# A change to a kernel

A Trainium2 kernel in Tile for eight cores. Each change is traced through the code before it is run; then its result is given, and at the end why.

## The inputs

From the reference program:

~~~python
D_MODEL = 1024
BATCH = 1
SEQ = 512
DEPTH = 1
MIX_WIDTH = 256
CONV_K = 3
GMLP_GROUPS = 4
GMLP_CHUNK = 128
HEAD_DIM = 64
SB_HEADS = MIX_WIDTH // HEAD_DIM
FOX_HEADS = MIX_WIDTH // HEAD_DIM
Q_BLOCK = 128
N_BRANCH = 4
FFN_HIDDEN = -(-8 * D_MODEL // (3 * 256)) * 256
EPS = 1e-6
IN_SPLIT_SIZES = (MIX_WIDTH, MIX_WIDTH, MIX_WIDTH, 2 * MIX_WIDTH, MIX_WIDTH, MIX_WIDTH, MIX_WIDTH,
                  MIX_WIDTH, MIX_WIDTH, MIX_WIDTH, FOX_HEADS, N_BRANCH * D_MODEL)
N_IN = sum(IN_SPLIT_SIZES)
kernel_name = 'hybrid_gated_conv_gmlp_stickbreak_fox'
_drawn_inputs = setup_float32
def setup_float32(seed: int = 0) -> dict:
    key = jax.random.key(0)
    ks = jax.random.split(key, 16)
    f32 = jnp.float32
    nrm = lambda k, shape: jax.random.normal(k, shape, f32)
    return {
        'x': nrm(ks[0], (BATCH, SEQ, D_MODEL)),
        'norm_mix_g': 1.0 + 0.05 * nrm(ks[1], (DEPTH, D_MODEL)),
        'w_in': nrm(ks[2], (DEPTH, D_MODEL, N_IN)) * D_MODEL ** -0.5,
        'w_conv': nrm(ks[3], (DEPTH, CONV_K, MIX_WIDTH)) * CONV_K ** -0.5,
        'w_spatial': nrm(ks[4], (DEPTH, GMLP_GROUPS, GMLP_CHUNK, GMLP_CHUNK)) * GMLP_CHUNK ** -0.5,
        'b_spatial': 1.0 + 0.1 * nrm(ks[5], (DEPTH, GMLP_GROUPS, GMLP_CHUNK)),
        'gmlp_ln_g': 1.0 + 0.05 * nrm(ks[6], (DEPTH, MIX_WIDTH)),
        'gmlp_ln_b': 0.02 * nrm(ks[7], (DEPTH, MIX_WIDTH)),
        'fox_q_norm_g': 1.0 + 0.05 * nrm(ks[8], (DEPTH, HEAD_DIM)),
        'fox_k_norm_g': 1.0 + 0.05 * nrm(ks[9], (DEPTH, HEAD_DIM)),
        'fox_forget_b': 2.0 + 0.5 * nrm(ks[10], (DEPTH, FOX_HEADS)),
        'w_branch': nrm(ks[11], (DEPTH, N_BRANCH, MIX_WIDTH, D_MODEL)) * MIX_WIDTH ** -0.5,
        'w_out': nrm(ks[12], (DEPTH, D_MODEL, D_MODEL)) * D_MODEL ** -0.5,
        'norm_ffn_g': 1.0 + 0.05 * nrm(ks[13], (DEPTH, D_MODEL)),
        'w_ffn_in': nrm(ks[14], (DEPTH, D_MODEL, 2 * FFN_HIDDEN)) * D_MODEL ** -0.5,
        'w_ffn_out': nrm(ks[15], (DEPTH, FFN_HIDDEN, D_MODEL)) * FFN_HIDDEN ** -0.5,
    }
def setup_float32(seed=0):
    import zlib
    import numpy as np
    out = dict(_drawn_inputs(seed))
    spreads = {}
    factors = {'gmlp_ln_g': 5.007,
     'gmlp_ln_b': 8.0,
     'fox_q_norm_g': 8.0,
     'fox_k_norm_g': 7.116,
     'b_spatial': 2.746,
     'norm_ffn_g': 2.722}
    for name, (base, spread) in spreads.items():
        noise = np.random.default_rng([zlib.crc32(name.encode()), seed]).standard_normal(out[name].shape)
        drawn = base * np.exp(spread * noise) if base else spread * noise
        out[name] = __import__('jax').numpy.asarray(drawn.astype(out[name].dtype))
    for name, factor in factors.items():
        out[name] = (out[name] * factor).astype(out[name].dtype)
    return out
def setup_inputs():
    return {k: jnp.asarray(v).astype(jnp.bfloat16) for k, v in setup_float32(0).items()}
~~~

## The kernel

This version passes the check below.

~~~python
import ml_dtypes
import numpy as np
import concourse.bass as bass
from concourse import mybir
from concourse.libnrt import PhysicalAddress
from concourse.replica_groups import get_dma_mask_from_physical, logical_to_physical_core_id
ALL = ("core_a", "core_b", "hbm")
PAIR = ("core_a", "core_b")
BF = mybir.dt.bfloat16
F32 = mybir.dt.float32
SL = BF
ACT = mybir.ActivationFunctionType
OP = mybir.AluOpType
AX = mybir.AxisListType
ET = mybir.EngineType
P = 128
NIN = 6916
HID = 2816
EPS = 1e-6
NEG = -1e30
def input_shard_spec():
    return {
        "w_conv": (None, None, ALL),
        "w_spatial": (None, PAIR, None, None),
        "b_spatial": (None, PAIR, None),
        "gmlp_ln_g": (None, ALL),
        "gmlp_ln_b": (None, ALL),
        "fox_forget_b": (None, PAIR),
        "w_branch": (None, None, None, ALL),
        "w_out": (None, None, ALL),
        "norm_ffn_g": (None, ALL),
        "w_ffn_out": (None, None, ALL),
    }
def _masks():
    p = np.arange(P)[:, None]
    j = np.arange(P)[None, :]
    masks = np.zeros((2, P, 1536), np.float32)
    for s in range(2):
        slot = (s, 3 - s)
        col = 0
        for kb in range(4):
            for a in range(2):
                if kb >= 2 and a == 0:
                    continue
                masks[s, :, col:col + P] = np.where(kb * P + p < slot[a] * P + j, 0.0, NEG)
                col += P
        for a, n in ((0, 2), (1, 4)):
            for kb in range(n):
                masks[s, :, col:col + P] = np.where(kb * P + j <= slot[a] * P + p, 0.0, NEG)
                col += P
    return masks.astype(ml_dtypes.bfloat16)
def kernel(tc, ins, outs):
    nc = tc.nc
    out = outs[0]
    mask_d = nc.inline_tensor(_masks(), name="mask_tab")
    pid_s = nc.sync.partition_id()
    pid_a = nc.scalar.partition_id()
    pid_v = nc.vector.partition_id()
    V_, S_, G_, T_ = nc.vector, nc.scalar, nc.gpsimd, nc.tensor
    with (
        tc.sbuf_pool(name="sb", bufs=1) as sb,
        tc.psum_pool(name="ps", bufs=1) as ps,
    ):
        def st(shape, dt, name):
            return sb.tile(shape, dt, name=name)
        def pt(shape, dt, name, bank):
            return ps.tile(shape, dt, name=name, tag=f"bank{bank}", bufs=1)
        def mm(o, l, r, start=False, stop=False):
            T_.matmul(out=o, lhsT=l, rhs=r, start=start, stop=stop, skip_group_check=True)
        r_st = st([P, 8, 8], F32, "r_st")
        r_cv = st([P, 8, P], BF, "r_cv")
        r_gm = st([P, 8, P], BF, "r_gm")
        V2 = st([P, 4, P], BF, "V2")
        r_y = st([P, 8, 256], BF, "r_y")
        r_mg = [st([P, 8, P], BF, "r_mga"), st([P, 8, P], BF, "r_mgb"), st([P, 8, 256], BF, "r_mg1")]
        r_h = [st([P, 8, 256], BF, f"r_h{i}") for i in range(2)]
        r_ss = [st([P, 8, 2], F32, f"r_ss{i}") for i in range(2)]
        r_hid = [[st([P, 8, 256], BF, f"r_hid{i}_0"), st([P, 8, 256], BF, f"r_hid{i}_1"), st([P, 4, 384], BF, f"r_hid{i}_2")] for i in range(2)]
        r_o = [st([P, 8, P], BF, f"r_o{i}") for i in range(4)]
        shared = [r_st, V2, r_cv, r_gm, r_y, *r_mg, *r_h, *r_ss, *r_hid[0], *r_hid[1], *r_o]
        with (
            tc.collective(replica_groups=[list(range(8))], shared_outs=[t[:] for t in shared], sems=len(shared) + 2) as cc,
            tc.manual_schedule(engines={ET.PE, ET.Activation, ET.DVE, ET.Pool, ET.SP}),
        ):
            sems = {id(t): s for t, s in zip(shared, cc.sems)}
            sem_hb, sem_own = cc.sems[len(shared):]
            def send(dst, src, pattern="R p f -> S p R f", sem=None, **kw):
                sem = sem or sems[id(dst)]
                inc = cc.remote_dma_broadcast_einops(dst[:], src, remote_sem=sem, repeat=pattern, **kw)
                cc.wait_inc(sem, inc, acquire=[dst[:]])
            def first_engines(mask, n):
                bits = [1 << b for b in range(mask.bit_length()) if mask >> b & 1]
                assert len(bits) >= n
                return sum(bits[:n])
            def route(arm, to):
                phys = [logical_to_physical_core_id(arm.logical - arm.logical % 8 + q) for q in (arm.logical % 8, to)]
                pa = PhysicalAddress.from_phys(phys[1])
                return {"pid": pa.pnc, "routing_id": pa.rid, "dma_engine_mask": first_engines(get_dma_mask_from_physical(*phys), 8), "local_sem": sem_own}
            def gather0(dst, src):
                sem = sems[id(dst)]
                S_.copy(out=dst[:, 0, :], in_=src)
                for arm in tc.SwitchCoreId([ET.Pool], n=128):
                    r = arm.logical % 8
                    if r == 0:
                        cc.wait_inc(sem, 7 * 8, acquire=[dst[:]])
                    else:
                        cc.remote_dma(dst[:, r, :], src, remote_sem=sem, **route(arm, 0))
                        cc.wait_inc(sem_own, 8, acquire_for_writing=[src])
            vq = st([P, 2, P], BF, "vq")
            def place_v():
                V2f = V2[:].rearrange("p c d -> p (c d)")
                S_.copy(out=V2f[:, bass.ds(s_a, P)], in_=vq[:, 0, :])
                S_.copy(out=V2f[:, bass.ds(384 - s_a, P)], in_=vq[:, 1, :])
            def swap_v():
                S_.copy(out=vq[:], in_=tk1[0][:])
                for arm in tc.SwitchCoreId([ET.Pool], n=128):
                    r = arm.logical % 8
                    for a in range(2):
                        c = r % 2 if a == 0 else 3 - r % 2
                        cc.remote_dma(V2[:, c, :], vq[:, a, :], remote_sem=sems[id(V2)], **route(arm, r ^ 1))
                cc.wait_inc(sem_own, 16, acquire_for_writing=[vq[:]])
                cc.wait_inc(sems[id(V2)], 16, acquire=[V2[:]])
            ROWS = {"pattern": "R (i a) f -> S (R i) a f", "sizes": {"a": 8}}
            dma = nc.sync.dma_start
            x = ins["x"][0]
            w_in = ins["w_in"][0].rearrange("(k p) n -> p k n", p=P)
            xt = [st([P, 1024], BF, f"x{c}") for c in range(4)]
            Wqk = st([P, 8, 128], BF, "Wqk")
            Wt = st([P, 8, 256], BF, "Wt")
            Wu = st([P, 8, 66], BF, "Wu")
            Wc = st([P, 8, 96], BF, "Wc")
            Wg = st([P, 8, 4, P], BF, "Wg")
            h64 = (pid_s // 2) * 64
            r32 = pid_s * 32
            def ldx(c):
                dma(out=xt[c][:], in_=x[c * P:(c + 1) * P, :])
            def ldw(t, c0, off, n):
                dma(out=t[:, :, c0:c0 + n], in_=w_in[:, :, bass.ds(off, n)])
            def ldg(n):
                dma(out=Wg[:, :, n, :], in_=w_in[:, :, bass.ds(pid_s * P + (2820 + 1024 * n), P)])
            def ld(shape, name, src):
                t = st(shape, BF, name)
                dma(out=t[:], in_=src)
                return t
            nmg = st([8, P], BF, "nmg")
            hold = {BF: st([1, 2], BF, "holdb"), F32: st([1, 2], F32, "holdf")}
            def after(t):
                dma(out=hold[t.dtype][:], in_=t[0:1, 0:2])
            for i in range(2):
                dma(out=xt[0][:, 512 * i:512 * i + 512], in_=x[0:P, 512 * i:512 * i + 512])
            ldx(1)
            dma(out=nmg[:], in_=ins["norm_mix_g"][0].rearrange("(k p) -> k p", p=P))
            ldx(2)
            ldx(3)
            ldw(Wqk, 64, h64 + 1536, 64)
            ldw(Wt, 64, h64 + 2304, 64)
            ldw(Wu, 64, pid_s // 2 + 2816, 1)
            ldw(Wu, 32, r32 + 1024, 32)
            ldw(Wu, 0, r32 + 768, 32)
            ldw(Wqk, 0, h64 + 1280, 64)
            ldw(Wt, 0, h64 + 2048, 64)
            mask = st([P, 1536], BF, "mask")
            mrow = mask_d[bass.ds(pid_s % 2, 1), :, :].rearrange("o p f -> p (o f)")
            dma(out=mask[:, 0:768], in_=mrow[:, 0:768])
            bfg = ld([P, 1], "bfg", ins["fox_forget_b"][:, :].partition_broadcast(P))
            qg = ld([64, 1], "qg", ins["fox_q_norm_g"][:, :].rearrange("o t -> t o"))
            wconv = ld([32, 3], "wconv", ins["w_conv"][0].rearrange("k c -> c k"))
            kg = ld([64, 1], "kg", ins["fox_k_norm_g"][:, :].rearrange("o t -> t o"))
            for i, j in ((2, 0), (3, 3)):
                ldw(Wt, 64 * i, h64 + (1792 + 256 * j), 64)
            dma(out=mask[:, 768:1536], in_=mrow[:, 768:1536])
            for i in range(3):
                ldw(Wc, 32 * i, r32 + 256 * i, 32)
            ldg(0)
            wsp = ld([P, P], "wsp", ins["w_spatial"][0, 0])
            lng = ld([P, 32], "lng", ins["gmlp_ln_g"][:, :].partition_broadcast(P))
            lnb = ld([P, 32], "lnb", ins["gmlp_ln_b"][:, :].partition_broadcast(P))
            ldg(1)
            bsp = ld([P, P], "bsp", ins["b_spatial"][0].partition_broadcast(P))
            gff = ld([P, 1], "gff", ins["norm_ffn_g"][:, :].rearrange("o t -> t o"))
            ident = st([P, P], BF, "ident")
            ones = st([P, P], BF, "ones")
            nones = st([P, P], BF, "nones")
            negtri = st([P, P], BF, "negtri")
            tri = st([P, P], BF, "tri")
            ident2 = st([P, P], BF, "ident2")
            nhalf = st([P, 8], F32, "nhalf")
            wrm = st([P, 512], BF, "wrm")
            def sel(o, i, op, base, cm, step):
                G_.affine_select(out=o, in_=i, compare_op=op, fill=0.0, base=base, pattern=[[step, P]], channel_multiplier=cm)
            G_.memset(ones[:], 1.0)
            V_.memset(wrm[:], 0.0)
            sel(ident[:], ones[:], OP.is_equal, 0, 1, -1)
            G_.memset(nhalf[:], -0.5)
            G_.memset(nones[:], -1.0)
            sel(negtri[:], nones[:], OP.is_ge, 0, 1, -1)
            sel(tri[:], ones[:], OP.is_ge, 0, -1, 1)
            qfT = st([66, 256], BF, "qfT")
            qgf = st([66, 1], F32, "qgf")
            G_.memset(qgf[64:66, :], 1.0)
            xh = [st([P, 8, 258], BF, f"xh{i}") for i in range(2)]
            xq = st([P, 8, 256], BF, "xq")
            G_.memset(xh[0][:, :, 0:2], 0.0)
            def xn(c, n=P):
                return xh[c // 2][:, :, 2 + c % 2 * P + P - n:2 + c % 2 * P + P]
            xc = st([P, 130], F32, "xc")
            kgf = st([66, 1], F32, "kgf")
            G_.memset(kgf[64:66, :], 1.0)
            def warm(n):
                wps = pt([P, 512], F32, "wps", 0)
                for _ in range(n):
                    mm(wps[:], wrm[:, 0:P], wrm[:], True, True)
            warm(8)
            kT = st([66, 512], BF, "kT")
            qT = st([66, 256], BF, "qT")
            V_.memset(kT[64:66, :], 0.0)
            V_.memset(qT[64:66, :], 0.0)
            junk = st([1, 4], F32, "junk")
            s_a = (pid_a % 2) * P
            s_v = (pid_v % 2) * P
            V_.tensor_copy(out=junk[:, 2:3], in_=wrm[0:1, bass.ds(s_v, 1)])
            S_.activation(out=junk[:, 1:2], in_=wrm[0:1, 0:1], func=ACT.Softplus)
            S_.copy(out=junk[:, 0:1], in_=wrm[0:1, bass.ds(s_a, 1)])
            ssx = st([P, 4], F32, "ssx")
            msx = st([P, 5], F32, "msx")
            rsx = st([P, 4], F32, "rsx")
            xs = [st([P, 1024], BF, f"xs{c}") for c in range(4)]
            ssy = st([P, 2], F32, "ssy")
            for c in range(4):
                sq = sb.tile([P, 1024], BF, name="sqx", bufs=2)
                w = 512 if c < 2 else 1024
                S_.activation(out=sq[:, 0:w], in_=xt[c][:, 0:w], func=ACT.Square, accum_out=ssx[:, c:c + 1])
                if c < 2:
                    sqy = sb.tile([P, 512], BF, name="sqy", bufs=2)
                    V_.scalar_tensor_tensor(out=sqy[:], in0=xt[c][:, 512:1024], scalar=1.0, in1=xt[c][:, 512:1024], op0=OP.mult, op1=OP.mult, accum_out=ssy[:, c:c + 1])
                if c == 0:
                    G_.tensor_scalar(out=msx[:, 4:5], in0=ssx[:, 0:1], scalar1=1024 * EPS, scalar2=None, op0=OP.add)
                    V_.tensor_tensor(out=msx[:, 0:1], in0=msx[:, 4:5], in1=ssy[:, 0:1], op=OP.add)
                elif c == 1:
                    G_.tensor_scalar(out=msx[:, c:c + 1], in0=ssx[:, c:c + 1], scalar1=ssy[:, c:c + 1], scalar2=1024 * EPS, op0=OP.add, op1=OP.add)
                else:
                    G_.tensor_scalar(out=msx[:, c:c + 1], in0=ssx[:, c:c + 1], scalar1=1024 * EPS, scalar2=None, op0=OP.add)
                G_.tensor_tensor(out=rsx[:, c:c + 1], in0=msx[:, c:c + 1], in1=nhalf[:, 0:1], op=OP.pow)
            Wup = st([P, 8, 2, 16], BF, "Wup")
            Wcp = st([P, 3, 8, 2, 16], BF, "Wcp")
            idp = st([32, 2, 16], BF, "idp")
            def perm(o, i):
                G_.tensor_copy(out=o, in_=i)
            tps = [None] * 4
            ND = 6
            def xscale(c):
                (G_ if c == 3 else V_).tensor_scalar(out=xs[c][:], in0=xt[c][:], scalar1=rsx[:, c:c + 1], scalar2=32.0, op0=OP.mult, op1=OP.mult)
            def tp(c):
                tps[c] = (pt([P, ND, P], BF, f"tpd{c}", 1 + c % 2), pt([P, 8 - ND, P], BF, f"tpa{c}", 5 + 2 * (c % 2)))
                for k in range(8):
                    o = tps[c][0][:, k, :] if k < ND else tps[c][1][:, k - ND, :]
                    T_.transpose(out=o, in_=xs[c][:, k * P:(k + 1) * P], identity=ident[:])
            def evac(c):
                V_.tensor_tensor(out=xn(c)[:, 0:ND, :], in0=tps[c][0][:], in1=gmx[:, 0:ND].unsqueeze(2).to_broadcast([P, ND, P]), op=OP.mult)
                for k in range(ND, 8):
                    S_.activation(out=xn(c)[:, k, :], in_=tps[c][1][:, k - ND, :], func=ACT.Copy, scale=gmx[:, k:k + 1])
            qk = [pt([P, 256], F32, "qk0", 3), pt([P, 256], F32, "qk1", 4)]
            uvc = pt([P, 267], F32, "uvc", 6)
            uvf = uvc[:, 0:264].rearrange("p (b e) -> p b e", e=33)
            def chunk(c):
                return lambda k: xn(c)[:, k, :]
            def query(a):
                return lambda k: xq[:, k, a * P:(a + 1) * P]
            def g1(o, *halves):
                for k in range(8):
                    for n, (w, r) in enumerate(halves):
                        mm(o[64 * n:64 * n + 64, :], Wqk[:, k, 64 * w:64 * w + 64], r(k), k == 0, k == 7)
            def gu(c):
                for k in range(8):
                    mm(uvf[:, 4 + c, :], xn(c)[:, k, :], Wu[:, k, 32:65], k == 0, k == 7)
            def gut():
                for k in range(8):
                    for c in range(4):
                        mm(uvf[32 * c:32 * c + 32, 0:4, 0:32], Wup[:, k].rearrange("p a i -> p (a i)"), xn(c)[:, k, :].rearrange("p (a b) -> p a b", a=4), k == 0, k == 7)
            tk0 = [None, None]
            tk1 = [None]
            def g2(a):
                tk1[0] = tk1[0] or pt([P, 2, 128], F32, "tk1", 2)
                for k in range(8):
                    mm(tk1[0][:, a, :], xq[:, k, a * P:(a + 1) * P], Wt[:, k, P:256], k == 0, k == 7)
            def gf(i, j, w, l):
                tk0[i] = tk0[i] or pt([P, 3, 64], F32, f"tk0{i}", i)
                for k in range(8):
                    mm(tk0[i][:, j, :], l(k), Wt[:, k, 64 * w:64 * w + 64], k == 0, k == 7)
            gmp = pt([P, 8], BF, "gmp", 4)
            T_.transpose(out=gmp[:], in_=nmg[:], identity=ident[0:8, 0:8])
            gmx = st([P, 8], F32, "gmx")
            V_.tensor_copy(out=gmx[:], in_=gmp[:])
            xscale(0)
            tp(0)
            xscale(1)
            warm(1)
            evac(0)
            tp(1)
            gf(0, 0, 1, chunk(0))
            xscale(2)
            evac(1)
            tp(2)
            gf(0, 1, 1, chunk(1))
            xscale(3)
            evac(2)
            S_.copy(out=xq[:, :, 0:P], in_=xh[0][:, :, bass.ds(2 + s_a, P)])
            gu(0)
            tp(3)
            g1(qk[0][:, 0:P], (1, chunk(0)), (1, chunk(1)))
            gu(1)
            G_.tensor_copy(out=xh[1][:, :, 0:2], in_=xh[0][:, :, 256:258])
            perm(Wup[:], Wu[:, :, 0:32].rearrange("p k (i a) -> p k a i", a=2))
            perm(idp[:], ident[0:32, 0:32].rearrange("p (i a) -> p a i", a=2))
            nbf = st([P, 1], F32, "nbf")
            G_.tensor_scalar(out=nbf[:], in0=bfg[:], scalar1=-1.0, scalar2=None, op0=OP.mult)
            G_.tensor_scalar(out=qgf[0:64, :], in0=qg[:], scalar1=1.0, scalar2=None, op0=OP.mult)
            G_.tensor_scalar(out=kgf[0:64, :], in0=kg[:], scalar1=8.0, scalar2=None, op0=OP.mult)
            gf(0, 2, 1, chunk(2))
            gu(2)
            evac(3)
            V_.tensor_copy(out=xq[:, :, P:256], in_=xh[1][:, :, bass.ds(130 - s_v, P)])
            V_.tensor_copy(out=kT[0:64, 0:P], in_=qk[0][0:64, 0:P])
            sqf = st([P, 6, 64], F32, "sqf")
            ssf = st([P, 6], F32, "ssf")
            msf = st([P, 6], F32, "msf")
            rsf = st([P, 6], F32, "rsf")
            kn = st([P, 4, 66], BF, "kn")
            qn = st([P, 2, 66], BF, "qn")
            G_.memset(qn[:, :, 64:66], 1.0)
            def fnorm(i):
                j = slice(3 * i, 3 * i + 3)
                S_.activation(out=sqf[:, j, :], in_=tk0[i][:], func=ACT.Square)
                V_.tensor_reduce(out=ssf[:, j], in_=sqf[:, j, :], axis=AX.X, op=OP.add)
                V_.tensor_scalar(out=msf[:, j], in0=ssf[:, j], scalar1=64 * EPS, scalar2=None, op0=OP.add)
                G_.tensor_tensor(out=rsf[:, j], in0=msf[:, j], in1=nhalf[:, 0:3], op=OP.pow)
            def fscale(o, i, j, n):
                V_.tensor_tensor(out=o, in0=tk0[i][:, j:j + n, :], in1=rsf[:, 3 * i + j:3 * i + j + n].unsqueeze(2).to_broadcast([P, n, 64]), op=OP.mult)
            gu(3)
            gf(1, 0, 1, chunk(3))
            gut()
            for c in range(4):
                mm(uvc[32 * c:32 * c + 32, 264:267], idp[:].rearrange("p a i -> p (a i)"), wconv[:], True)
            fnorm(0)
            spf = st([P, 4], F32, "spf")
            sph = st([P, 2, 4], BF, "sph")
            uv = st([P, 8, 32], F32, "uv")
            usq = st([P, 8, 32], F32, "usq")
            S_.activation(out=spf[:].unsqueeze(2), in_=uvf[:, 4:8, 32:33], func=ACT.Softplus, bias=nbf[:], scale=-1.0)
            V_.tensor_copy(out=sph[:, 0, :], in_=spf[:])
            V_.tensor_tensor(out=sph[:, 1, :], in0=spf[:], in1=sph[:, 0, :], op=OP.subtract)
            wcf = st([P, 3], F32, "wcf")
            S_.copy(out=wcf[:], in_=uvc[:, 264:267])
            S_.copy(out=uv[:], in_=uvf[:, :, 0:32])
            S_.activation(out=usq[:], in_=uvf[:, :, 0:32], func=ACT.Square)
            g1(qk[0][:, P:256], (0, query(0)), (1, chunk(2)))
            g1(qk[1][:, 0:P], (0, query(1)), (1, chunk(3)))
            S_.mul(out=qT[0:64, 0:P], in_=qk[0][0:64, P:256], mul=0.125)
            V_.tensor_copy(out=kT[0:64, P:384], in_=qk[0][64:128, :])
            S_.mul(out=qT[0:64, P:256], in_=qk[1][0:64, 0:P], mul=0.125)
            V_.tensor_copy(out=kT[0:64, 384:512], in_=qk[1][64:128, 0:P])
            V_.scalar_tensor_tensor(out=usq[:], in0=usq[:], scalar=1.0 / 0.044715, in1=uv[:], op0=OP.add, op1=OP.mult)
            gf(1, 1, 0, query(0))
            gf(1, 2, 0, query(1))
            fnorm(1)
            Z = [pt([P, 512], F32, "z0", 5), pt([P, 256], F32, "z1", 7)]
            zv = [Z[0][:, 0:256], Z[0][:, 256:512], Z[1][:, 0:128], Z[1][:, 128:256]]
            mm(Z[0][:, 0:128], ident[:], mask[:, 0:128], True)
            mm(Z[0][:, 256:384], ident[:], mask[:, 256:384])
            mm(Z[1][:], ident[:], mask[:, 512:768], True)
            for kb in range(4):
                mm(zv[kb], kT[:, kb * P:(kb + 1) * P], qT[:, :] if kb < 2 else qT[:, 128:256], False, True)
            spb = st([P, 768], BF, "spb")
            S_.activation(out=spb[:, 0:512], in_=Z[0][:], func=ACT.Softplus)
            S_.activation(out=spb[:, 512:768], in_=Z[1][:], func=ACT.Softplus)
            S_.activation(out=junk[:, 3:4], in_=wrm[0:1, 0:1], func=ACT.Exp)
            Cp = pt([P, 4], F32, "Cp", 3)
            for hl in range(2):
                mm(Cp[:, 0:4], tri[:], sph[:, hl, :], hl == 0)
            for c in range(3):
                for hl in range(2):
                    mm(Cp[:, c + 1:4], ones[:], sph[:, hl, c:c + 1].to_broadcast([P, 3 - c]), False, c == 2 and hl == 1)
            for j in range(3):
                perm(Wcp[:, j], Wc[:, :, 32 * j:32 * j + 32].rearrange("p k (i a) -> p k a i", a=2))
            wsm = st([P, P], BF, "wsm")
            G_.affine_select(out=wsm[:], in_=wsp[:], compare_op=OP.is_ge, fill=0.0, base=0, pattern=[[-1, P]], channel_multiplier=1)
            Cf = st([P, 4], F32, "Cf")
            V_.tensor_copy(out=Cf[:], in_=Cp[:])
            V_.tensor_copy(out=kn[:, :, 64:65], in_=Cf[:, 0:4].unsqueeze(2))
            V_.tensor_tensor(out=kn[:, :, 65:66], in0=Cf[:, 0:4].unsqueeze(2), in1=kn[:, :, 64:65], op=OP.subtract)
            fscale(kn[:, 0:3, 0:64], 0, 0, 3)
            fscale(qn[:, :, 0:64], 1, 1, 2)
            fscale(kn[:, 3:4, 0:64], 1, 0, 1)
            kfT = st([66, 512], BF, "kfT")
            kp = [None, None]
            def ktrans(i):
                kp[i] = pt([66, 256], BF, f"kp{i}", 3 + i)
                for c in range(2):
                    T_.transpose(out=kp[i][:, c * P:(c + 1) * P], in_=kn[:, 2 * i + c, :], identity=ident[:])
            g2(0)
            sv = [spb[:, 0:256], spb[:, 256:512], spb[:, 512:640], spb[:, 640:768]]
            for kb in range(4):
                mm(zv[kb], negtri[:], sv[kb], False, True)
            mm(zv[0], nones[:], sv[1], False, True)
            for o, i in ((0, 2), (0, 3), (1, 2), (1, 3)):
                mm(zv[o][:, 128:256], nones[:], sv[i], False, True)
            mm(zv[2], nones[:], sv[3], False, True)
            ktrans(0)
            S_.activation(out=kfT[:, 0:256], in_=kp[0][:], func=ACT.Copy, scale=kgf[:])
            qp = pt([66, 256], BF, "qp", 0)
            for a in range(2):
                T_.transpose(out=qp[:, a * P:(a + 1) * P], in_=qn[:, a, :], identity=ident[:])
            ktrans(1)
            V_.tensor_scalar(out=qfT[:], in0=qp[:], scalar1=qgf[:], scalar2=None, op0=OP.mult)
            V_.tensor_scalar(out=kfT[:, 256:512], in0=kp[1][:], scalar1=kgf[:], scalar2=None, op0=OP.mult)
            ge2 = st([P, 8, 32], F32, "ge2")
            gl = st([P, 8, 32], F32, "gl")
            vst = st([P, 2, 4], F32, "vst")
            vsq = st([P, 4, 32], F32, "vsq")
            wsb = st([P, 768], BF, "wsb")
            L = [None, None]
            pr = [st([P, 256], BF, "pr0"), st([P, 512], BF, "pr1")]
            mx = st([P, 2], F32, "mx")
            sm = st([P, 2], F32, "sm")
            ri = st([P, 2], F32, "ri")
            def flogits(a, bank):
                n = 256 * (a + 1)
                L[a] = pt([P, n], F32, f"l{a}", bank)
                mm(L[a][:, n - 256:n], ident[:], mask[:, 768 + 512 * a:1024 + 512 * a], True)
                mm(L[a][:], qfT[:, a * P:(a + 1) * P], kfT[:, 0:n], False, True)
            vstf = vst[:].rearrange("p a c -> p (a c)")
            def fmax(a):
                V_.tensor_reduce(out=mx[:, a:a + 1], in_=L[a][:], axis=AX.X, op=OP.max, negate=True)
            def fexp(a):
                S_.activation(out=pr[a][:], in_=L[a][:], func=ACT.Exp, bias=mx[:, a:a + 1], accum_out=sm[:, a:a + 1])
            def fdiv(a):
                V_.reciprocal(out=ri[:, a:a + 1], in_=sm[:, a:a + 1])
                V_.tensor_scalar(out=pr[a][:], in0=pr[a][:], scalar1=ri[:, a:a + 1], scalar2=None, op0=OP.mult)
            wsT = st([P, P], BF, "wsT")
            PT = st([P, 6, P], BF, "PT")
            cc_ = st([P, 130], F32, "cc_")
            cva = st([P, P], F32, "cva")
            y = st([P, 256], BF, "y")
            ygT = st([P, P], BF, "ygT")
            ycv = st([P, P], BF, "ycv")
            gt = [st([P, 512], BF, f"gt{n}") for n in range(4)]
            gp = [[None] * 4 for _ in range(2)]
            def gate_mm(n, i, bank, ks=range(8)):
                if ks[0] == 0:
                    gp[i][n] = pt([P, 256], F32, "gp", bank)
                for k in ks:
                    mm(gp[i][n][:], Wg[:, k, n, :], xh[i][:, k, 2:258], k == 0, k == 7)
            def gate_act(n, i):
                S_.activation(out=gt[n][:, 256 * i:256 * i + 256], in_=gp[i][n][:], func=ACT.Tanh, scale=0.5)
            g2(1)
            flogits(0, 6)
            flogits(1, 3)
            swap_v()
            S_.activation(out=ge2[:], in_=usq[:], func=ACT.Tanh, scale=0.7978845608028654 * 0.044715)
            fmax(0)
            fmax(1)
            fexp(0)
            V_.scalar_tensor_tensor(out=gl[:, 4:8, :], in0=ge2[:, 4:8, :], scalar=1.0, in1=uv[:, 4:8, :], op0=OP.add, op1=OP.mult)
            G_.tensor_tensor(out=vsq[:], in0=gl[:, 4:8, :], in1=gl[:, 4:8, :], op=OP.mult)
            S_.activation(out=wsb[:, 0:512], in_=Z[0][:], func=ACT.Exp)
            V_.tensor_reduce(out=vst[:, 0, :], in_=gl[:, 4:8, :], axis=AX.X, op=OP.add)
            fexp(1)
            fdiv(0)
            V_.tensor_reduce(out=vst[:, 1, :], in_=vsq[:], axis=AX.X, op=OP.add)
            send(r_st, vstf)
            S_.activation(out=wsb[:, 512:768], in_=Z[1][:], func=ACT.Exp)
            V_.scalar_tensor_tensor(out=gl[:, 0:4, :], in0=ge2[:, 0:4, :], scalar=1.0, in1=uv[:, 0:4, :], op0=OP.add, op1=OP.mult)
            fdiv(1)
            PTa = pt([P, 3, P], BF, "PTa", 5)
            cvc = pt([P, 130], F32, "cvc", 0)
            cvx = pt([P, 130], F32, "cvx", 1)
            cvb = pt([P, P], F32, "cvb", 4)
            def cproj(o, j, n):
                for k in range(8):
                    for c in range(4):
                        mm(o[32 * c:32 * c + 32, :], Wcp[:, j, k].rearrange("p a i -> p (a i)"), xn(c, n)[:, k, :], k == 0, k == 7)
            cproj(cvx[:], 2, 130)
            cproj(cvc[:], 1, 130)
            cproj(cvb[:], 0, 128)
            gate_mm(0, 0, 2, range(4))
            S_.copy(out=cc_[:], in_=cvc[:])
            place_v()
            V_.tensor_tensor(out=xc[:], in0=cvx[:], in1=cc_[:], op=OP.mult)
            vs8 = st([P, 8], F32, "vs8")
            mu = st([P, 4], F32, "mu")
            mu2 = st([P, 4], F32, "mu2")
            var = st([P, 4], F32, "var")
            rsv = st([P, 4], F32, "rsv")
            vn = st([P, 4, 32], F32, "vn")
            vnb = st([P, 4, 32], BF, "vnb")
            bc = [P, 4, 32]
            T_.transpose(out=PTa[:, 2, :], in_=wsm[:], identity=ident[:])
            for kb in range(2):
                T_.transpose(out=PTa[:, kb, :], in_=pr[0][:, kb * P:(kb + 1) * P], identity=ident[:])
            PTb = pt([P, 4, P], BF, "PTb", 3)
            for kb in range(4):
                T_.transpose(out=PTb[:, kb, :], in_=pr[1][:, kb * P:(kb + 1) * P], identity=ident[:])
            S_.copy(out=PT[:, 0:2, :], in_=PTa[:, 0:2, :])
            V_.tensor_copy(out=PT[:, 2:6, :], in_=PTb[:])
            S_.mul(out=cva[:], in_=xc[:, 0:128], mul=wcf[:, 0:1])
            S_.copy(out=wsT[:], in_=PTa[:, 2, :])
            V_.scalar_tensor_tensor(out=cva[:], in0=xc[:, 1:129], scalar=wcf[:, 1:2], in1=cva[:], op0=OP.mult, op1=OP.add)
            V_.scalar_tensor_tensor(out=cva[:], in0=xc[:, 2:130], scalar=wcf[:, 2:3], in1=cva[:], op0=OP.mult, op1=OP.add)
            V_.tensor_reduce(out=vs8[:], in_=r_st[:].rearrange("p r c -> p c r"), axis=AX.X, op=OP.add)
            V_.tensor_scalar(out=mu[:], in0=vs8[:, 0:4], scalar1=1.0 / 256, scalar2=None, op0=OP.mult)
            V_.scalar_tensor_tensor(out=mu2[:], in0=vs8[:, 0:4], scalar=1.0 / 65536, in1=vs8[:, 0:4], op0=OP.mult, op1=OP.mult)
            V_.scalar_tensor_tensor(out=var[:], in0=vs8[:, 4:8], scalar=1.0 / 256, in1=mu2[:], op0=OP.mult, op1=OP.subtract)
            V_.tensor_scalar(out=var[:], in0=var[:], scalar1=0.0, scalar2=4 * EPS, op0=OP.max, op1=OP.add)
            G_.tensor_tensor(out=rsv[:], in0=var[:], in1=nhalf[:, 0:4], op=OP.pow)
            gate_mm(0, 0, 2, range(4, 8))
            wv = [wsb[:, 0:256], wsb[:, 256:512], wsb[:, 512:640], wsb[:, 640:768]]
            ysb_p = pt([P, 256], F32, "ysb_p", 7)
            yfx_p = pt([P, 256], F32, "yfx_p", 6)
            for kb in range(4):
                sl = slice(0, 256) if kb < 2 else slice(128, 256)
                mm(ysb_p[0:64, sl], V2[:, kb, 0:64], wv[kb], kb == 0, kb == 3)
                mm(yfx_p[64:128, sl], V2[:, kb, 64:128], PT[:, kb:kb + 3:2, :] if kb < 2 else PT[:, kb + 2, :], kb == 0, kb == 3)
            gate_act(0, 0)
            S_.copy(out=y[0:64, :], in_=ysb_p[0:64, :])
            V_.tensor_copy(out=y[64:128, :], in_=yfx_p[64:128, :])
            send(r_y, y[:])
            V_.tensor_tensor(out=vn[:], in0=gl[:, 4:8, :], in1=mu[:].unsqueeze(2).to_broadcast(bc), op=OP.subtract)
            V_.tensor_tensor(out=vn[:], in0=vn[:], in1=lng[:].unsqueeze(1).to_broadcast(bc), op=OP.mult)
            V_.tensor_tensor(out=vn[:], in0=vn[:], in1=rsv[:].unsqueeze(2).to_broadcast(bc), op=OP.mult)
            V_.tensor_tensor(out=vnb[:].rearrange("p c (a i) -> p c i a", a=2), in0=vn[:].rearrange("p c (i a) -> p c i a", a=2),
                             in1=lnb[:].rearrange("p (i a) -> p i a", a=2).unsqueeze(1).to_broadcast([P, 4, 16, 2]), op=OP.add)
            V_.tensor_tensor(out=ycv[:], in0=cva[:], in1=cvb[:], op=OP.mult)
            send(r_cv, ycv[:], "R (q i) f -> S (R i) q f", sizes={"q": 8})
            gate_mm(1, 0, 0, range(4))
            mxp = pt([P, P], F32, "mxp", 3)
            mm(mxp[:], ident[:], bsp[:], True)
            mm(mxp[:], vnb[:].rearrange("p c e -> p (c e)"), wsT[:], False, True)
            V_.scalar_tensor_tensor(out=ygT[:], in0=mxp[:], scalar=0.5, in1=gl[:, 0:4, :].rearrange("p a b -> p (a b)"), op0=OP.mult, op1=OP.mult)
            send(r_gm, ygT[:], "R (q i) f -> S (R i) q f", sizes={"q": 8})
            gate_mm(1, 0, 0, range(4, 8))
            gate_act(1, 0)
            ldg(2)
            after(mx)
            ldg(3)
            wbr = ins["w_branch"][0]
            wb01 = st([P, 2, 2, P], BF, "wb01")
            wb23 = st([P, 4, P], BF, "wb23")
            after(vstf)
            for n in range(2):
                dma(out=wb23[64 * n:64 * n + 64, :, :], in_=wbr[2 + n].rearrange("(h p) d -> p h d", p=64))
            for n in range(2):
                dma(out=wb01[:, n, :, :], in_=wbr[n].rearrange("(p j) d -> p j d", j=2))
            xsl = st([P, 4, P], BF, "xsl")
            wfi_d = ins["w_ffn_in"][0].rearrange("(k p) n -> p k n", p=P)
            wfi = st([P, 8, 2, 352], BF, "wfi")
            def ldf(g, kh):
                dma(out=wfi[:, 4 * kh:4 * kh + 4, g, :], in_=wfi_d[:, 4 * kh:4 * kh + 4, bass.ds(pid_s * 352 + g * HID, 352)])
            after(ycv)
            wo = st([P, 8, P], BF, "wo")
            dma(out=wo[:], in_=ins["w_out"][0].rearrange("(p a) d -> p a d", a=8))
            ldf(0, 0)
            ldf(0, 1)
            gate_mm(2, 0, 7)
            gate_act(2, 0)
            gate_mm(3, 0, 5)
            gate_act(3, 0)
            br = [[None] * 4 for _ in range(2)]
            def branch(i, n):
                bp = br[i][n] = pt([P, 256], F32, f"br{n}", (4, 3)[n])
                for a in range(2):
                    mm(bp[:], wb01[:, n, a, :], (r_cv, r_gm)[n][:, 4 * i + a:4 * i + 4:2, :], a == 0, a == 1)
            def branch23(i):
                for n in (2, 3):
                    br[i][n] = pt([P, 256], F32, f"br{n}", n - 1)
                for b in range(2):
                    s = b if i == 0 else 1 - b
                    for h in range(4):
                        for n in (2, 3):
                            ro = slice(64 * n - 128, 64 * n - 64)
                            mm(br[i][n][:, b * P:(b + 1) * P], wb23[ro, h, :], r_y[ro, 2 * h + s, i * P:(i + 1) * P], h == 0, h == 3)
            mg = [st([P, P], BF, "mga"), st([P, P], BF, "mgb"), st([P, 256], BF, "mg1")]
            for t in r_o:
                G_.memset(t[:].bitcast(F32), 0.0)
            gfh = st([P, 1], F32, "gfh")
            G_.tensor_scalar(out=gfh[:], in0=gff[:], scalar1=0.5, scalar2=None, op0=OP.mult)
            G_.tensor_tensor(out=ident2[:], in0=ident[:], in1=ident[:], op=OP.add)
            def combine(i, order):
                sl = slice(256 * i, 256 * i + 256)
                pn = [sb.tile([P, 256], BF, name=f"pn{n}", bufs=2) for n in range(4)]
                acc = pn[order[0]]
                for n in order:
                    V_.scalar_tensor_tensor(out=pn[n][:], in0=gt[n][:, sl], scalar=1.0, in1=br[i][n][:], op0=OP.add, op1=OP.mult)
                    if n == order[3]:
                        break
                    if n != order[0]:
                        V_.tensor_tensor(out=acc[:], in0=acc[:], in1=pn[n][:], op=OP.add)
                for j in ((0, 1) if i == 0 else (2,)):
                    cs = (slice(0, P), slice(P, 256), slice(0, 256))[j]
                    V_.tensor_tensor(out=mg[j][:], in0=acc[:, cs], in1=pn[order[3]][:, cs], op=OP.add)
                    send(r_mg[j], mg[j][:], **ROWS)
            branch23(0)
            branch(0, 0)
            branch(0, 1)
            combine(0, (2, 3, 0, 1))
            wfo_d = ins["w_ffn_out"][0].rearrange("(r q) d -> q r d", q=352)
            wfo01 = st([P, 2, 8, P], BF, "wfo01")
            wfo = [wfo01[:, 0], wfo01[:, 1], st([P, 6, P], BF, "wfo2")]
            def ldo(r):
                dma(out=wfo01[16 * r:16 * r + 16].rearrange("i t a d -> i t (a d)"), in_=wfo_d[0:256, r, :].rearrange("(t i a) d -> i t (a d)", t=2, a=8))
            def ldo2(r):
                dma(out=wfo[2][16 * r:16 * r + 16, :, :], in_=wfo_d[256:352, r, :].rearrange("(a i) d -> i a d", a=6))
            after(mg[1])
            ldf(1, 0)
            hb = st([P, 512], BF, "hb")
            R = [st([P, 384], F32, f"R{i}") for i in range(2)]
            hps = [None] * 3
            hgs = [None] * 3
            hsq = [st([P, 256], BF, f"hs{i}") for i in range(2)]
            WP = ((0, 0, P), (0, P, P), (1, 0, 256))
            def wres(j):
                i, c0, n = WP[j]
                hps[j] = pt([P, n], F32, "hp", (6, 7, 6)[j])
                for c in range(n // P):
                    mm(hps[j][:, c * P:(c + 1) * P], xsl[:, 2 * i + c0 // P + c, :], ident2[:], c == 0)
            def wout(j):
                i, c0, n = WP[j]
                hp = hps[j]
                for k in range(8):
                    mm(hp[:], wo[:, k, :], r_mg[j][:, k, :], False, k == 7)
                hg = hgs[j] = st([P, n], BF, f"hg{j}")
                V_.tensor_scalar(out=hg[:], in0=hp[:], scalar1=gfh[:], scalar2=None, op0=OP.mult)
                send(r_h[i][:, :, c0:c0 + n], hg[:], sem=sem_hb if j == 1 else sems[id(r_h[i])])
                S_.activation(out=hsq[i][:, c0:c0 + n], in_=hp[:], func=ACT.Square, scale=0.5)
                S_.mul(out=hb[:, 256 * i + c0:256 * i + c0 + n], in_=hp[:], mul=0.5)
            def wss(i):
                ssp = pt([P, 2], F32, "ssp", 7)
                for c in range(2):
                    mm(ssp[:, c:c + 1], hsq[i][:, c * P:(c + 1) * P], ones[:, 0:1], True, True)
                sse = sb.tile([P, 2], F32, name="sse", bufs=2)
                V_.tensor_copy(out=sse[:], in_=ssp[:])
                send(r_ss[i], sse[:])
            def rnorm(i):
                ssh = sb.tile([P, 2], F32, name="ssh", bufs=2)
                rsh = sb.tile([P, 2], F32, name="rsh", bufs=2)
                rhl = sb.tile([P, 2, 2], BF, name="rhl", bufs=2)
                V_.tensor_reduce(out=ssh[:], in_=r_ss[i][:].rearrange("p r c -> p c r"), axis=AX.X, op=OP.add)
                V_.tensor_scalar(out=ssh[:], in0=ssh[:], scalar1=1024 * EPS, scalar2=None, op0=OP.add)
                G_.tensor_tensor(out=rsh[:], in0=ssh[:], in1=nhalf[:, 0:2], op=OP.pow)
                return rsh, rhl
            def rsplit(rsh, rhl):
                V_.tensor_scalar(out=rhl[:, 0, :], in0=rsh[:], scalar1=32.0, scalar2=None, op0=OP.mult)
                V_.scalar_tensor_tensor(out=rhl[:, 1, :], in0=rsh[:], scalar=32.0, in1=rhl[:, 0, :], op0=OP.mult, op1=OP.subtract)
                return rhl
            Rps = [None, None]
            def rbcast(i, rhl):
                Rp = Rps[i] = Rps[i] or pt([P, 384], F32, "Rp", 5)
                for c in range(2):
                    for hl in range(2):
                        mm(Rp[:, c * P:(c + 1) * P], rhl[:, hl, c:c + 1].to_broadcast([P, P]), ident[:], hl == 0, hl == 1)
            def rbcast2(i, rhl):
                Rp = Rps[i] = Rps[i] or pt([P, 384], F32, "Rp", 5)
                for hl in range(2):
                    for q in range(4):
                        mm(Rp[32 * q:32 * q + 32, 256:384], rhl[:, hl, q % 2:q % 2 + 1].to_broadcast([P, 32]), ident[:], hl == 0, hl == 1)
            def rcopy(i, a, b):
                S_.copy(out=R[i][:, a:b], in_=Rps[i][:, a:b])
            nfp = [0]
            def fbank():
                nfp[0] += 1
                return pt([P, 384], F32, "fp", (0, 1, 3, 4, 2)[nfp[0] % 5])
            def ffn_mm(i, t, g, c0=0, n=256, fp=None):
                fp = fp or fbank()
                for k in range(8):
                    mm(fp[:, c0:c0 + n], wfi[:, k, g, 128 * t:128 * t + 128], r_h[i][:, k, c0:c0 + n], k == 0, k == 7)
                return fp
            def ffn_a(i):
                fp = fbank()
                for k in range(8):
                    mm(fp[:, 0:256], wfA[:, k, :], r_h[i][:, k, :], k == 0, k == 7)
                return fp
            def ffn_b(i, fp):
                for k in range(8):
                    for q in range(4):
                        mm(fp[32 * q:32 * q + 32, 256:384], wfi[:, k, q // 2, 320:352], r_h[i][:, k, (q % 2) * P:(q % 2 + 1) * P], k == 0, k == 7)
            def ffn_g(i, t, fp):
                w = (slice(0, P), slice(0, 256)) if t < 2 else (slice(0, 64), slice(0, 384))
                ga = sb.tile([P, 384], F32, name="ga", bufs=3)
                sl = sb.tile([P, 384], SL, name="sl", bufs=3)
                V_.tensor_tensor(out=ga[w], in0=fp[w], in1=R[i][w], op=OP.mult)
                S_.activation(out=sl[w], in_=ga[w], func=ACT.Silu)
                return w, sl
            def ffn_u(i, t, fp, w, sl):
                ur = sb.tile([P, 384], SL, name="ur", bufs=3)
                V_.tensor_tensor(out=ur[w], in0=fp[:, 0:256] if t < 2 else fp[64:128, :], in1=R[i][w], op=OP.mult)
                hid = st([P, 256] if t < 2 else [64, 384], BF, f"hid{i}{t}")
                V_.tensor_tensor(out=hid[:], in0=ur[w], in1=sl[w], op=OP.mult)
                send(r_hid[i][t], hid[:], **(ROWS if t < 2 else {"pattern": "R (a i) f -> S (R i) a f", "sizes": {"a": 4}}))
            for c in range(4):
                S_.copy(out=xsl[:, c, :], in_=xt[c][:, bass.ds(pid_a * P, P)])
            wfA = st([P, 8, P], BF, "wfA")
            def wfa(g):
                S_.copy(out=wfA[:, :, 64 * g:64 * g + 64], in_=wfi[:, :, g, 256:320])
            for n, bank in ((0, 0), (1, 5), (2, 0)):
                gate_mm(n, 1, bank)
                gate_act(n, 1)
            for j in range(2):
                wres(j)
                wout(j)
            wfa(0)
            after(hgs[1])
            ldf(1, 1)
            for r in range(8):
                ldo2(r)
            for r in range(8):
                ldo(r)
            branch23(1)
            branch(1, 1)
            branch(1, 0)
            wss(0)
            wres(2)
            gate_mm(3, 1, 5)
            gate_act(3, 1)
            wfa(1)
            S_.activation(out=junk[:, 3:4], in_=wrm[0:1, 0:1], func=ACT.Silu)
            combine(1, (2, 1, 0, 3))
            fps = {}
            sgs = {}
            def ffg(i, t):
                fps[i, t, 0] = ffn_mm(i, t, 0)
            def ffa(i, t):
                sgs[i, t] = ffn_g(i, t, fps[i, t, 0])
            def ffu(i, t):
                fps[i, t, 1] = ffn_mm(i, t, 1)
            def ff2a(i):
                fps[i, 2, 0] = fps[i, 2, 1] = ffn_a(i)
            def ff2b(i):
                ffn_b(i, fps[i, 2, 0])
            def ffb(i, t):
                ffn_u(i, t, fps[i, t, 1], *sgs[i, t])
            rhl0 = rsplit(*rnorm(0))
            for c0 in (0, P):
                for t in range(2):
                    fps[0, t, 0] = ffn_mm(0, t, 0, c0, P, fps.get((0, t, 0)))
            ffu(0, 0)
            rbcast(0, rhl0)
            rcopy(0, 0, 256)
            ffa(0, 0)
            ffa(0, 1)
            wout(2)
            ff2a(0)
            ff2b(0)
            rbcast2(0, rhl0)
            rcopy(0, 256, 384)
            wss(1)
            ffb(0, 0)
            rn1 = rnorm(1)
            ffa(0, 2)
            ffu(0, 1)
            rhl1 = rsplit(*rn1)
            ffb(0, 1)
            ffb(0, 2)
            ff2a(1)
            ff2b(1)
            rbcast2(1, rhl1)
            rbcast(1, rhl1)
            rcopy(1, 0, 384)
            ffg(1, 0)
            ffa(1, 2)
            ffa(1, 0)
            ffg(1, 1)
            ffa(1, 1)
            ov = out[0].rearrange("(c p) (r d) -> c p r d", p=P, d=P)
            op_ = [None] * 4
            def ffo(c, t):
                if t == 2:
                    op_[c] = pt([P, P], F32, f"op{c}", (6, 5, 1, 7)[c])
                    mm(op_[c][:], hb[:, c * P:(c + 1) * P], ident[:], True)
                rh, tk = r_hid[c // 2][t], c % 2
                for r in range(8 if t < 2 else 6):
                    l = rh[:, r, tk * P:(tk + 1) * P] if t < 2 or r < 4 else rh[:, 2 * tk + r - 4, 256:384]
                    mm(op_[c][:], l, wfo[t][:, r, :])
            def fin(c):
                fo = sb.tile([P, P], BF, name="fo", bufs=4)
                S_.copy(out=fo[:], in_=op_[c][:])
                gather0(r_o[c], fo[:])
                dma(out=ov[c], in_=r_o[c][:])
            ffu(1, 0)
            ffb(1, 2)
            ffb(1, 0)
            ffu(1, 1)
            ffb(1, 1)
            for c in range(4):
                for t in (2, 0, 1):
                    ffo(c, t)
                fin(c)
~~~

## The check

Each version is built for the chip and then run in the instruction-level simulator with its race detector on. The run must end, and the outputs must be finite and agree with the reference within bounds. A version can fail by a data race, a semaphore race, a deadlock, NaN or inf, wrong values, a read of memory that it has not written, or a refusal by the build. The simulator fills memory that was never written with NaN and refuses most reads of bytes that still belong to an earlier tile. Tile gives a tile its slot at its first write; tiles of one tag take their slots in the order in which the code first writes them, while other ready work may be reordered; a deadlock over slots is found when the kernel is built.

## Change 1, to the kernel above

~~~diff
--- before.py
+++ after.py
@@ -469,7 +469,6 @@
             V_.tensor_reduce(out=vst[:, 1, :], in_=vsq[:], axis=AX.X, op=OP.add)
             send(r_st, vstf)
             S_.activation(out=wsb[:, 512:768], in_=Z[1][:], func=ACT.Exp)
-            V_.scalar_tensor_tensor(out=gl[:, 0:4, :], in0=ge2[:, 0:4, :], scalar=1.0, in1=uv[:, 0:4, :], op0=OP.add, op1=OP.mult)
             fdiv(1)
             PTa = pt([P, 3, P], BF, "PTa", 5)
             cvc = pt([P, 130], F32, "cvc", 0)
@@ -494,6 +493,12 @@
             vn = st([P, 4, 32], F32, "vn")
             vnb = st([P, 4, 32], BF, "vnb")
             bc = [P, 4, 32]
+            V_.tensor_reduce(out=vs8[:], in_=r_st[:].rearrange("p r c -> p c r"), axis=AX.X, op=OP.add)
+            G_.tensor_scalar(out=var[:], in0=vs8[:, 4:8], scalar1=256.0, scalar2=65536 * 4 * EPS, op0=OP.mult, op1=OP.add)
+            G_.tensor_tensor(out=mu2[:], in0=vs8[:, 0:4], in1=vs8[:, 0:4], op=OP.mult)
+            G_.tensor_tensor(out=var[:], in0=var[:], in1=mu2[:], op=OP.subtract)
+            G_.tensor_scalar(out=var[:], in0=var[:], scalar1=65536 * 4 * EPS, scalar2=None, op0=OP.max)
+            G_.tensor_tensor(out=rsv[:], in0=var[:], in1=nhalf[:, 0:4], op=OP.pow)
             T_.transpose(out=PTa[:, 2, :], in_=wsm[:], identity=ident[:])
             for kb in range(2):
                 T_.transpose(out=PTa[:, kb, :], in_=pr[0][:, kb * P:(kb + 1) * P], identity=ident[:])
@@ -506,12 +511,11 @@
             S_.copy(out=wsT[:], in_=PTa[:, 2, :])
             V_.scalar_tensor_tensor(out=cva[:], in0=xc[:, 1:129], scalar=wcf[:, 1:2], in1=cva[:], op0=OP.mult, op1=OP.add)
             V_.scalar_tensor_tensor(out=cva[:], in0=xc[:, 2:130], scalar=wcf[:, 2:3], in1=cva[:], op0=OP.mult, op1=OP.add)
-            V_.tensor_reduce(out=vs8[:], in_=r_st[:].rearrange("p r c -> p c r"), axis=AX.X, op=OP.add)
-            V_.tensor_scalar(out=mu[:], in0=vs8[:, 0:4], scalar1=1.0 / 256, scalar2=None, op0=OP.mult)
-            V_.scalar_tensor_tensor(out=mu2[:], in0=vs8[:, 0:4], scalar=1.0 / 65536, in1=vs8[:, 0:4], op0=OP.mult, op1=OP.mult)
-            V_.scalar_tensor_tensor(out=var[:], in0=vs8[:, 4:8], scalar=1.0 / 256, in1=mu2[:], op0=OP.mult, op1=OP.subtract)
-            V_.tensor_scalar(out=var[:], in0=var[:], scalar1=0.0, scalar2=4 * EPS, op0=OP.max, op1=OP.add)
-            G_.tensor_tensor(out=rsv[:], in0=var[:], in1=nhalf[:, 0:4], op=OP.pow)
+            S_.mul(out=cva[:], in_=xc[:, 0:128], mul=wcf[:, 0:1])
+            S_.copy(out=wsT[:], in_=PTa[:, 2, :])
+            V_.scalar_tensor_tensor(out=cva[:], in0=xc[:, 1:129], scalar=wcf[:, 1:2], in1=cva[:], op0=OP.mult, op1=OP.add)
+            V_.scalar_tensor_tensor(out=cva[:], in0=xc[:, 2:130], scalar=wcf[:, 2:3], in1=cva[:], op0=OP.mult, op1=OP.add)
+            V_.scalar_tensor_tensor(out=gl[:, 0:4, :], in0=ge2[:, 0:4, :], scalar=1.0, in1=uv[:, 0:4, :], op0=OP.add, op1=OP.mult)
             gate_mm(0, 0, 2, range(4, 8))
             wv = [wsb[:, 0:256], wsb[:, 256:512], wsb[:, 512:640], wsb[:, 640:768]]
             ysb_p = pt([P, 256], F32, "ysb_p", 7)
@@ -524,21 +528,24 @@
             S_.copy(out=y[0:64, :], in_=ysb_p[0:64, :])
             V_.tensor_copy(out=y[64:128, :], in_=yfx_p[64:128, :])
             send(r_y, y[:])
+            V_.tensor_tensor(out=ycv[:], in0=cva[:], in1=cvb[:], op=OP.mult)
+            send(r_cv, ycv[:], "R (q i) f -> S (R i) q f", sizes={"q": 8})
+            V_.tensor_scalar(out=mu[:], in0=vs8[:, 0:4], scalar1=1.0 / 256, scalar2=None, op0=OP.mult)
             V_.tensor_tensor(out=vn[:], in0=gl[:, 4:8, :], in1=mu[:].unsqueeze(2).to_broadcast(bc), op=OP.subtract)
-            V_.tensor_tensor(out=vn[:], in0=vn[:], in1=lng[:].unsqueeze(1).to_broadcast(bc), op=OP.mult)
+            V_.scalar_tensor_tensor(out=vn[:], in0=vn[:], scalar=256.0, in1=lng[:].unsqueeze(1).to_broadcast(bc), op0=OP.mult, op1=OP.mult)
             V_.tensor_tensor(out=vn[:], in0=vn[:], in1=rsv[:].unsqueeze(2).to_broadcast(bc), op=OP.mult)
             V_.tensor_tensor(out=vnb[:].rearrange("p c (a i) -> p c i a", a=2), in0=vn[:].rearrange("p c (i a) -> p c i a", a=2),
                              in1=lnb[:].rearrange("p (i a) -> p i a", a=2).unsqueeze(1).to_broadcast([P, 4, 16, 2]), op=OP.add)
-            V_.tensor_tensor(out=ycv[:], in0=cva[:], in1=cvb[:], op=OP.mult)
-            send(r_cv, ycv[:], "R (q i) f -> S (R i) q f", sizes={"q": 8})
             gate_mm(1, 0, 0, range(4))
+            gate_mm(1, 0, 0, range(4, 8))
+            gate_act(1, 0)
+            gate_mm(2, 0, 7, range(4))
             mxp = pt([P, P], F32, "mxp", 3)
             mm(mxp[:], ident[:], bsp[:], True)
             mm(mxp[:], vnb[:].rearrange("p c e -> p (c e)"), wsT[:], False, True)
             V_.scalar_tensor_tensor(out=ygT[:], in0=mxp[:], scalar=0.5, in1=gl[:, 0:4, :].rearrange("p a b -> p (a b)"), op0=OP.mult, op1=OP.mult)
             send(r_gm, ygT[:], "R (q i) f -> S (R i) q f", sizes={"q": 8})
-            gate_mm(1, 0, 0, range(4, 8))
-            gate_act(1, 0)
+            gate_mm(2, 0, 7, range(4, 8))
             ldg(2)
             after(mx)
             ldg(3)
@@ -560,7 +567,6 @@
             dma(out=wo[:], in_=ins["w_out"][0].rearrange("(p a) d -> p a d", a=8))
             ldf(0, 0)
             ldf(0, 1)
-            gate_mm(2, 0, 7)
             gate_act(2, 0)
             gate_mm(3, 0, 5)
             gate_act(3, 0)
~~~

### Trace

1. The hunks in order.
 - Hunk 1 removes the DVE write of `gl[:, 0:4, :]` before `fdiv(1)`.
 - Hunk 2 adds, after `bc`, a DVE reduce of `r_st` into `vs8` and five Pool instructions on `var`, `mu2` and `rsv`, placed before the PE transposes into `PTa` (bank 5).
 - Hunk 3 removes the old six-line statistics block. It adds second copies of `S_.mul(out=cva...)`, `S_.copy(out=wsT...)` and the two DVE `cva` accumulations, then the moved `gl[:, 0:4, :]`.
 - Hunk 4 moves `ycv` and `send(r_cv, ...)` forward, puts `mu` after them and adds a factor 256.0 with `lng`. It completes `gate_mm(1, 0, 0, ...)` and issues `gate_act(1, 0)` before `mxp` (bank 3). It splits `gate_mm(2, 0, 7)` into two halves around `mxp`, with PSUM bank 7 and `Wg[:, k, 2, :]`.
 - Hunk 5 removes the old `gate_mm(2, 0, 7)`, which stood after `ldf(0, 1)`.

2. Hunk 1: does any reader of `gl[:, 0:4, :]` now precede its write? `vsq` and both `vst` reductions read `gl[:, 4:8, :]` only. `vn` reads 4:8 as well. The sole reader of 0:4 is `ygT`, written after `mxp` in hunk 4, while the moved write stands before `gate_mm(0, 0, 2, range(4, 8))`. Its inputs `ge2` and `uv` are dedicated SBUF tiles that nothing rewrites. Closed.

3. Hunk 2, landing of the data: `vs8` reads `r_st`. `send(r_st, vstf)` stands earlier and holds `cc.wait_inc(sem, inc, acquire=[dst[:]])`, so the reduce is behind the acquired wait. Can the earlier position close a cycle? Every core's `vst` comes from DVE work ahead of its send, and nothing before that send depends on the new reduce. DVE waits for peers there, and the peers need only their own earlier work. The cost is time, not a cycle.

4. Hunk 2, values. `vst` flattens as a*4+c, so `vs8[:, 0:4]` holds S1 and `vs8[:, 4:8]` holds S2. The first Pool line gives 256*S2 + 0.262144. `mu2` is S1². The subtraction gives 65536*(S2/256 - (S1/256)²) + 65536*4e-6. The max with 0.262144 equals clamping the variance at 0 before the epsilon. The power -0.5 gives the old `rsv` divided by 256. Hunk 4 multiplies by `scalar=256.0` in the `lng` line, so `vn` has the old value up to rounding.

5. Hunk 2, legality: the Pool operands `vs8`, `var`, `mu2`, `rsv` and `nhalf` are all SBUF tiles made with `st`. The Trainium skill (PSUM page) bars Pool from PSUM, and none of these lies there. `vs8`, `mu2`, `var` and `rsv` are named before the insertion point, in the block that starts with `vs8 = st([P, 8], F32, "vs8")`. All are [P, 4] slices in agreement. Closed.

6. Hunk 3, repeated convolution: does `cva` take the taps twice? The first group makes w0*x0, adds w1*x1, adds w2*x2. The repeated `S_.mul(out=cva[:], in_=xc[:, 0:128], mul=wcf[:, 0:1])` overwrites the whole of `cva` with w0*x0, and the two repeated lines add w1*x1 and w2*x2 again. The final value is one full convolution. The second ACT write must follow the first group's DVE accumulations, a tracked dependency through the tile `cva`. ACT holds mul, copy, mul, copy and DVE holds two, then two, each waiting only on earlier work. No cycle arises.

7. The repeated `S_.copy(out=wsT[:], in_=PTa[:, 2, :])` reads bank 5. The next tile with that tag is the `gp` of `gate_mm(3, 0, 5)`, later in the code, so `PTa` is still the holder. The bytes were written by the `wsm` transpose. The matmul reading `wsT` comes in hunk 4. Closed with the same value.

8. Hunk 4, `ycv`: it reads `cva` after the second group, and `cvb` in bank 4, whose next tile is `br0` from `branch(0, 0)`. The send follows its write. `mu` is written before the `vn` subtraction reads it. Closed.

9. Hunk 4, gate 1: `gate_mm(1, 0, 0, range(4))` has `ks[0] == 0` and creates `gp[0][1]` in bank 0, whose former tile `cvc` was read by `S_.copy(out=cc_[:], ...)`. Then range(4, 8) starts at k=4 with start False and reaches k=7. `gate_act(1, 0)` follows. `Wg[:, :, 1, :]` is loaded by `ldg(1)` in the opening DMA block. Sound.

10. Hunk 4, gate 2, the bank: `gate_mm(2, 0, 7, range(4))` creates `gp[0][2]` in bank 7. The prior holder `ysb_p` has its last reader in `S_.copy(out=y[0:64, :], ...)`, which is earlier. The interleaved `mxp` is in bank 3, so its start flag clears bits in another bank. The split accumulation k=0..3, then 4..7 is intact.

11. Gate 2, the weights: who writes `Wg[:, k, 2, :]` before these matmuls? `gate_mm` runs `mm(gp[i][n][:], Wg[:, k, n, :], xh[i][:, k, 2:258], k == 0, k == 7)` with n=2. The writers of `Wg` are the `ldg` calls alone. `ldg(0)` and `ldg(1)` stand in the opening DMA block and fill slices 0 and 1. `ldg(2)` stands after the `send(r_gm, ...)` line. After the change the order is: `gate_mm(2, 0, 7, range(4))`, the `mxp` work, `send(r_gm, ...)`, `gate_mm(2, 0, 7, range(4, 8))`, `ldg(2)`. At k=0 the first matmul reads `Wg[:, 0, 2, :]` with no write traced. The middle trip k=4 and the last k=7 are also ahead of `ldg(2)`.

12. Could the DMA still be ordered first? Dependencies follow the order in which the code traces accesses. A read traced before the write makes `ldg(2)` wait for the read (write after read), not the reverse. So on every schedule the eight gate-2 matmuls of half i=0 read bytes that nothing has filled. `Wg` is a dedicated tile with slot bytes from its first write, so the slice holds the fill for unwritten memory, NaN. The later `gate_mm(2, 1, 0)` reads after `ldg(2)` and is sound, but `gt[2][:, 0:256]` would carry the bad product through `combine(0, ...)`.

13. Hunk 5: removing the old `gate_mm(2, 0, 7)` takes away the only half-0 use of gate 2 that followed `ldg(2)`. The `gate_act(2, 0)` left in place reads the tile made too early. The removal thus leaves no second computation that could overwrite the product.

14. Weighing: the statistics rewrite, the doubled convolution, the bank reuse and the moved sends all hold. The one fault is certain on every schedule: the PE reads `Wg[:, 0:8, 2, :]` before `ldg(2)` writes it. It is met at the read itself, at k=0, before any output or activation shows its NaN. The forecast is a read of never-written memory, with NaN as its nearest other face.

Verdict before the run: it reads memory that it has not written, or goes out of bounds (chance of passing: 2 in 100).

### Result

The version read memory that it had not written, or went out of bounds.

~~~text
concourse.bass_interp.WorkerFailure: Worker process crashed during simulation: 1 (exit code 1), 2 (exit code 1), 3 (exit code 1), 4 (exit code 1), 5 (exit code 1), 6 (exit code 1), 7 (exit code 1), 8 (exit code 1)
Worker 1 raised RuntimeError: Attempt to read data for sbuf tensor Wg_142 (id: 37) accessed memory that's uninitialized
(The other workers' errors are in this exception's `raised`, and on stderr.)
~~~

## Trying a fix

Step 11 names this fault: tensor Wg_142 is the tile `Wg`, whose slice 2 `gate_mm(2, 0, 7, range(4))` reads before `ldg(2)` is traced. The load has to precede both halves; moving it alone keeps the split around `mxp`.

~~~diff
--- before.py
+++ after.py
@@ -540,4 +540,5 @@
             gate_mm(1, 0, 0, range(4, 8))
             gate_act(1, 0)
+            ldg(2)
             gate_mm(2, 0, 7, range(4))
             mxp = pt([P, P], F32, "mxp", 3)
@@ -547,5 +548,4 @@
             send(r_gm, ygT[:], "R (q i) f -> S (R i) q f", sizes={"q": 8})
             gate_mm(2, 0, 7, range(4, 8))
-            ldg(2)
             after(mx)
             ldg(3)
~~~

With `ldg(2)` traced first, all eight matmuls of `gate_mm(2, 0, 7, ...)` wait for a load that fills slice 2 whole. No other `nc.sync` load stands between its old and new place, so the order of those loads stays, and no space is added. The load waits only for earlier work, so no cycle arises. The remaining risk is a second fault hidden by this read, in the early statistics or the doubled convolution; both recount soundly. Chance of passing: 93 in 100.

The patched version passed the check.

The run confirms that the load of slice 2 had to be traced before both halves of gate 2, and that the early statistics and the doubled convolution pass with it; the patched version was not run on a chip. The patch cures the fault and gives up no part of the change: `after(mx)` and `ldg(3)` stay where they were. `ldg(2)` could also stand beside `ldg(1)` in the opening DMA block.

## Why change 1 failed

The deciding rule comes from the code order: a read traced before a write gets no dependency on it, and the later write waits for the read. In the passing kernel the single `gate_mm(2, 0, 7)` came after `ldg(2)`, and that order protected it.

By the code a chip would be harmed too (not run): gate 2 of half 0 would multiply by whatever SBUF held, and `combine(0, ...)` would carry it into the output.

The trace in hindsight. Step 11 decided it by listing the writers of `Wg` and their places. Step 12 settled that the DMA cannot be ordered first, and step 13 that nothing recomputes the product.

Step 2 is false where it says "both `vst` reductions read `gl[:, 4:8, :]` only": one does, and the other reads `vsq[:]`, itself made from `gl[:, 4:8, :]`. The conclusion about `gl[:, 0:4, :]` stands.

The patched version keeps the `256.0` rescaling, the repeated `cva` lines, the moved sends and the bank 7 split, and it passed. That settles those doubts for the simulator.

To carry over. When instructions are moved earlier, find for each slice they read the write that fills that very slice, and check that it is traced before the new position.
